# A change to a kernel

A Trainium2 kernel in Tile. Each change is traced through the code before it is run; then its result is given, and at the end why.

## The inputs

From the reference program:

~~~python
D_MODEL = 1024
BATCH = 1
SEQ = 1024
DEPTH = 2
N_A = DEPTH // 2
N_B = DEPTH - N_A
CHUNK = 128
D_GATE = D_MODEL
N_GROUPS = 8
GROUP_DIM = D_GATE // N_GROUPS
N_HEADS = 8
HEAD_DIM = 64
V_DIM = 2 * HEAD_DIM
QK_WIDTH = N_HEADS * 2 * HEAD_DIM
V_WIDTH = N_HEADS * V_DIM
Q_BLOCK = 128
D_FF = int(math.ceil(8 * D_MODEL / 3 / 256) * 256)
EPS = 1e-6
kernel_name = "yoco_gmlp_diffattn_alibi_swiglu"
_drawn_inputs = setup_inputs
def setup_inputs(seed: int = 0) -> dict:
    key = jax.random.key(seed)
    ks = jax.random.split(key, 20)
    f32 = jnp.float32
    def w(k, shape, fan_in):
        return jax.random.normal(k, shape, f32) * (fan_in ** -0.5)
    def gain(k, shape):
        return 1.0 + 0.05 * jax.random.normal(k, shape, f32)
    return {
        "x": jax.random.normal(ks[0], (BATCH, SEQ, D_MODEL), f32),
        "a_norm": gain(ks[1], (N_A, D_MODEL)),
        "a_w_in": w(ks[2], (N_A, D_MODEL, 2 * D_GATE), D_MODEL),
        "a_v_norm": gain(ks[3], (N_A, D_GATE)),
        "a_w_sp": w(ks[4], (N_A, N_GROUPS, CHUNK, CHUNK), CHUNK),
        "a_b_sp": 1.0 + 0.1 * jax.random.normal(ks[5], (N_A, N_GROUPS, CHUNK), f32),
        "a_w_out": w(ks[6], (N_A, D_GATE, D_MODEL), D_GATE),
        "ffn_norm": gain(ks[7], (DEPTH, D_MODEL)),
        "ffn_w_gu": w(ks[8], (DEPTH, D_MODEL, 2 * D_FF), D_MODEL),
        "ffn_w_down": w(ks[9], (DEPTH, D_FF, D_MODEL), D_FF),
        "kv_norm": gain(ks[10], (D_MODEL,)),
        "kv_w": w(ks[11], (D_MODEL, QK_WIDTH + V_WIDTH), D_MODEL),
        "b_norm": gain(ks[12], (N_B, D_MODEL)),
        "b_w_q": w(ks[13], (N_B, D_MODEL, QK_WIDTH), D_MODEL),
        "b_lambda": 0.1 * jax.random.normal(ks[14], (N_B, 4, HEAD_DIM), f32),
        "b_subln": gain(ks[15], (N_B, V_DIM)),
        "b_w_o": w(ks[16], (N_B, V_WIDTH, D_MODEL), V_WIDTH),
        "final_norm": gain(ks[17], (D_MODEL,)),
    }
def setup_inputs(seed=0):
    import zlib
    import numpy as np
    out = dict(_drawn_inputs(seed))
    spreads = {}
    factors = {'b_norm': 2.912}
    for name, (base, spread) in spreads.items():
        noise = np.random.default_rng([zlib.crc32(name.encode()), seed]).standard_normal(out[name].shape)
        drawn = base * np.exp(spread * noise) if base else spread * noise
        out[name] = __import__('jax').numpy.asarray(drawn.astype(out[name].dtype))
    for name, factor in factors.items():
        out[name] = (out[name] * factor).astype(out[name].dtype)
    return out
~~~

## The kernel

This version passes the check below. Parts that the changes do not touch are left out, as marked.

~~~python
import math
from contextlib import ExitStack, contextmanager
import concourse.bass as bass
import concourse.tile as tile
from concourse import mybir
from concourse.masks import make_identity
from concourse._compat import with_exitstack
F32 = mybir.dt.float32
F32R = mybir.dt.float32r
BF16 = mybir.dt.bfloat16
AF = mybir.ActivationFunctionType
ALU = mybir.AluOpType
PSUM = bass.MemoryType.PSUM
P = 128
D = 1024
S = 1024
KD = D // P
# ... lines 18 to 20 left out
H = 8
EPS = 1e-6
BIG = 3.0e38
# ... lines 24 to 26 left out
class Tensor:
# ... lines 28 to 33 left out
    def _keep(self, i):
        if self.kept is not None:
# ... lines 36 to 38 left out
    def note(store, name, i):
        store.setdefault(name, []).append(i.ins)
    @contextmanager
    def keep(self, store, name):
        before = self.kept
        if name:
            self.kept = store.setdefault(name, [])
        yield
        self.kept = before
    def order(self, store, names):
        line = [i for n in names for i in store[n]]
        info = mybir.DependencyInfo(mybir.DependencyClass.NoSync, mybir.DependencyReason.DATA)
        for a, b in zip(line, line[1:]):
            self.tc.add_manual_dep(b, a.name, info, reason="order of issue")
@with_exitstack
def trunk(ctx, tc, out, x, a_norm, w_z, w_u, gv, w_spT, b_sp, w_out, ffn_norm, w_gu, w_down,
          kv_norm, w_k, w_v, b_norm, w_q, b_lambda, b_subln, w_o, final_norm):
    nc = tc.nc
    V, A, G = nc.vector, nc.scalar, nc.gpsimd
    T = Tensor(tc, nc.tensor)
    def pool(stack, name, bufs=1, **kw):
        return stack.enter_context(tc.tile_pool(name=name, bufs=bufs, reuse_waits="tile", **kw))
    def right(stack, name, bufs=1):
        return pool(stack, name, bufs, side="right")
    const = ctx.enter_context(tc.tile_pool(name="const", bufs=1))
    right(ctx, "even").tile([P, 8], F32, name="even")
# ... lines 65 to 75 left out
    A.activation(junk[:, :1], mhalf, AF.Gelu_apprx_tanh)
# ... lines 77 to 84 left out
    def new_x(src=None):
        ts = [xs.tile([P, D], F32, name="x", tag="xs") for _ in range(NT)]
        ts = ts[4:] + ts[:4]
        for t in range(NT):
            if src is not None:
                nc.sync.dma_start(out=ts[t], in_=src[t])
        return ts
    def rstd_of(ss, scale, name):
        m = sm.tile([P, 1], F32, name=name + "_m", tag="s_m")
        V.tensor_scalar(m, ss, scale, EPS, ALU.mult, ALU.add)
# ... lines 95 to 99 left out
    class Norm:
        def __init__(self, c, acc, sq):
            self.c, self.n, self.acc, self.sq, self.parts = c, c.stop - c.start, acc, sq, []
        def add(self, x, last=False):
            part = self.acc if not self.parts else self.sq()
            A.activation(part, x[:, self.c], AF.Square)
# ... lines 106 to 109 left out
        def finish(self, col, row, name=None):
            nt = self.n // P
            with T.keep(line, name and name + ("col",)):
                for j in range(nt):
                    for i, p in enumerate(self.parts):
# ... lines 115 to 117 left out
            if name:
                T.note(line, name + ("mean",), i)
            r = sm.tile([P, 4], F32, name="nr4")
            marks["pow"] = G.tensor_tensor(r[:, :nt], m[:, :nt], mhalf.broadcast_to([P, nt]), op=ALU.pow).ins
            with T.keep(line, name and name + ("row",)):
                for j in range(nt):
                    T.transpose(row[:, j * P:j * P + P], r[:, j:j + 1].broadcast_to([P, P]), ident)
            return r
    def scale(x, c, row, gain=None):
        n = c.stop - c.start
        if gain is None:
            return V.tensor_tensor(x[:, c], x[:, c], row[:, :n], op=ALU.mult)
        return V.scalar_tensor_tensor(x[:, c], x[:, c], gain, row[:, :n], ALU.mult, ALU.mult)
    def split(hi, lo, src):
        A.copy(hi, src)
        return V.tensor_tensor(lo, src, hi.bitcast(F32), op=ALU.subtract)
    def new_hT(*pools):
        hi, lo = [], []
        for h in range(2):
            hp = pools[h % len(pools)]
            hi.append(hp.tile([P, KD, 512], F32R, name="hT_hi", tag="hT"))
            lo.append(hp.tile([P, KD, 512], F32R, name="hT_lo", tag="hT"))
        return hi, lo
    class Pieces:
        def __init__(self, raw_pool, raw_tag, w_pools, pattern):
            self.raw, self.raw_tag, self.w, self.pattern, self.n = raw_pool, raw_tag, w_pools, pattern, 0
        def __call__(self, ap, gain=None, raw=None, parts=1):
            if raw is None:
                raw = self.raw.tile([P, 1024], F32, name="raw", tag=self.raw_tag)
            for c in (slice(0, 512), slice(512, 1024)) if parts == 2 and gain is None else (slice(0, 1024),):
# ... lines 148 to 150 left out
            hi = p.tile([P, 1024], F32R, name="w_hi")
            lo = p.tile([P, 1024], F32R, name="w_lo")
            if gain is None:
                for i in range(parts):
                    c = slice(i * 1024 // parts, (i + 1) * 1024 // parts)
                    split(hi[:, c], lo[:, c], raw[:, c])
            elif gain.shape[1] == 2:
                for k in range(2):
                    c = slice(k * 512, k * 512 + 512)
                    A.activation(hi[:, c], raw[:, c], AF.Copy, scale=gain[:, k:k + 1])
                    i = V.scalar_tensor_tensor(lo[:, c], raw[:, c], gain[:, k:k + 1], hi[:, c].bitcast(F32), ALU.mult, ALU.subtract)
                    T.note(line, ("vlo", self.n), i)
            else:
                v = raw.rearrange("p (k c) -> p k c", c=P)
                G.tensor_tensor(v, v, gain.unsqueeze(2).broadcast_to([P, KD, P]), op=ALU.mult)
                for i in range(parts):
                    c = slice(i * 1024 // parts, (i + 1) * 1024 // parts)
                    split(hi[:, c], lo[:, c], raw[:, c])
            return hi, lo
    def mm3(ps, terms, name=None):
        n = len(terms)
        for i, ((ah, al), (bh, bl)) in enumerate(terms):
# ... lines 173 to 176 left out
    line = {}
    def proj_rows(mmp, hT, get_piece, ncb, post, name, skip=0):
        hi, lo = hT
        for cb in range(ncb):
            ws = [get_piece(cb, kp) for kp in range(4)]
            for t in range(0 if cb else skip, NT):
                h, c = t // 4, slice((t % 4) * P, (t % 4) * P + P)
                ps = mmp.tile([P, 512], F32, name="mm")
                terms = []
                for k in range(KD):
                    wh, wl = ws[k // 2]
                    cs = slice((k % 2) * 512, (k % 2) * 512 + 512)
                    terms.append(((hi[h][:, k, c], lo[h][:, k, c]), (wh[:, cs], wl[:, cs])))
                mm3(ps, terms, (name, cb, t))
                post(cb, t, ps)
    x_v = x.rearrange("(k p) s -> k p s", p=P)
    out_v = out.rearrange("(k p) s -> k p s", p=P)
    fgains = []
    xscr = [tc.dram_tile([NT, P, D], F32, name=f"xscr{i}") for i in range(4)]
    ascr = [tc.dram_tile([7, NF // 2, P, 512], F32, name=f"ascr{i}") for i in range(2)]
    vscr = tc.dram_tile([H, P, NT, 2 * P], F32R, name="vscr")
    oscr = tc.dram_tile([2, P, H, S], F32R, name="oscr")
    def ffn_up(entry, layer, ascr):
        with ExitStack() as st:
            xt = entry.xt
# ... lines 202 to 231 stand in the diff
                    names.insert(i, ("sum", 1, 1, m))
                T.order(line, names)
            else:
                T.order(line, [("outlo", 2, 0), ("sum", 0, 0, 0), ("sum", 0, 0, 1), ("outlo", 2, 1), ("sum", 0, 0, 2), ("sum", 0, 0, 3), ("outlo", 2, 2)])
                wl = lambda i: ("outlo", 6, i)
                sc = lambda k: ("scale", 0, 0, k)
                sm_ = lambda m: ("sum", 0, 1, m)
                b = lambda n, k: ("lo", 0, n, k)
# ... lines 240 to 253 stand in the diff
                A.copy(near, src)
                A.copy(w[:, 0], src)
                T.note(line, name, V.tensor_tensor(w[:, 1], near, w[:, 0].bitcast(F32), op=ALU.subtract))
                return w
            def multiply(ps, w, b, start, name):
                for k in range(4):
                    with T.keep(line, name + (k,)):
                        T.matmul(ps, w[:, 0, k], hi[b][:, k], start=start and k == 0, stop=False, skip_group_check=not start)
                        T.matmul(ps, w[:, 0, k], lo[b][:, k], start=False, stop=False, skip_group_check=not start)
                        T.matmul(ps, w[:, 1, k], hi[b][:, k], start=False, stop=k == 3, skip_group_check=not start)
            def snap(name, src, bufs=1):
                r = op.tile([P, 512], F32, name=name, bufs=bufs)
                A.copy(r, src)
                return r
            def sums(j, gu):
                raw = (raw1 if n_raw[0] % 2 else raw0).tile([P, 2, 2, 4, P], F32, name="graw")
# ... lines 270 to 276 stand in the diff
                return a11, a12, a22, s1, s2, s3, s4
            def sum4(j, gu, a12, s2, s4):
                T.note(line, ("S4", layer, j, gu), G.tensor_tensor(s4, a12, s2, op=ALU.subtract))
            def store(j, g, u, place=None):
                (G if j else V).tensor_tensor(g, g, u, op=ALU.mult)
                if place is not None:
                    nc.sync.dma_start(out=ascr[place, j], in_=g)
            def store_sums(j, a11, a12, a21, a22, room):
                s1, s2, s3, s4 = room
                for to, x, y, op_, place in ((s1, a12, a22, ALU.add, 1), (s2, s1, a11, ALU.subtract, 2), (s3, a11, a12, ALU.subtract, 4),
                                             (s4, a21, s2, ALU.subtract, 3)):
                    G.tensor_tensor(to, x, y, op=op_)
                    nc.sync.dma_start(out=ascr[place, j], in_=to)
            def unit(gu, res):
# ... lines 291 to 296 stand in the diff
                yield
# ... lines 298 to 315 stand in the diff
            SUMS = {}
            def finer(n):
                src = [xt[k + (4 if n == "B21" else 0)][:, h0] for k in range(4)]
                halves = lambda t: t.rearrange("p (k c) -> p k c", k=2)
                names = iter(("c211", "c121", "c210", "c211"))
                f, o = {}, {}
                def room(i):
                    f[i] = halves(xt[i][:, h1] if n == "B21" else op.tile([P, 512], F32, name=next(names)))
                def total(i, x, y):
                    for k in range(2):
                        T.note(line, ("f", layer, n), G.tensor_tensor(f[i][:, k], x(k), y(k), op=ALU.subtract))
                def parts(i):
                    t = xs.tile([P, 2, 2, 256], F32R, name="fine", tag="xs")
                    split(t[:, 0], t[:, 1], f[i])
                    o[i] = t[:, 0], t[:, 1]
                q0, q1 = slice(0, 256), slice(256, 512)
                for i in range(3):
                    room(i)
                total(0, lambda k: src[k][:, q1], lambda k: src[k][:, q0])
                total(2, lambda k: src[k + 2][:, q1], lambda k: src[k][:, q1])
                total(1, lambda k: src[k + 2][:, q1], lambda k: f[0][:, k])
                if n == "T4":
                    parts(0)
                room(3)
                total(3, lambda k: src[k + 2][:, q0], lambda k: f[1][:, k])
                for i in range(n == "T4", 4):
                    parts(i)
                q = lambda k, c: (hi[n][:, k, c], lo[n][:, k, c])
                SUMS[n] = {1: q(slice(0, 2), q0), 2: q(slice(2, 4), q0), 3: q(slice(2, 4), q1), 5: o[0], 6: o[1], 7: o[2], 4: o[3]}
            class Finer:
                def __init__(self, j, n, ag, au, ends):
# ... lines 347 to 349 left out
                    a11, a12, a21, a22 = (t[:, i:i + 2] for t in (ag, au) for i in (0, 2))
                    self.s1 = ps["s1"].tile([P, 2, P], F32, name="s1")
                    G.tensor_tensor(self.s1, a21, a22, op=ALU.add)
                    w = weight(ag, ("w", layer, j, n, 1))
                    self.w = {1: w[:, :, 0:2], 2: w[:, :, 2:4]}
                    G.tensor_tensor(a21, a11, a21, op=ALU.subtract)
                    G.tensor_tensor(a11, self.s1, a11, op=ALU.subtract)
                    G.tensor_tensor(a12, a12, a11, op=ALU.subtract)
                def weights(self, i):
                    if i == 5:
                        self.w[5] = weight(self.s1, ("w", layer, self.j, self.n, 5))
# ... lines 361 to 363 left out
                def mul(self, i):
                    ps, start = self.ps[i], i == 1 or i == 2 and self.n == "B21"
# ... lines 366 to 372 left out
            def pair(j):
                c0, c1 = slice(0, 256), slice(256, 512)
                A_ = [sums(j, gu) for gu in range(2)]
                Z, X = ([mmp[i].tile([P, 512], F32, name="mm") for _ in range(n)] for i, n in ((0, 1), (2, 2)))
                W = mmp[0].tile([P, 2, 256], F32, name="mm")
                Z.append(mmp[0].tile([P, 512], F32, name="mm"))
                def product(ps, src, b, gu, start):
                    multiply(ps, weight(src, ("w", layer, j, gu, b)), b, start, (layer, j, gu, b))
# ... lines 381 to 383 left out
                product(X[0], a11g, "B11", 0, True)
                c11g = snap("c110", X[0], 2)
                product(Z[0], s1g, "T1", 0, True)
                c22g = snap("c220", Z[0])
                sum4(j, 0, a12g, s2g, s4g)
                product(X[0], s2g, "T2", 0, False)
                c12g = snap("c120", X[0])
                product(X[1], a11u, "B11", 1, True)
                c11u = snap("c111", X[1])
                product(X[0], s3g, "T3", 0, False)
                add(c22g, X[0])
                product(Z[0], s4g, "B22", 0, False)
                add(c12g, Z[0])
                product(Z[1], s1u, "T1", 1, True)
                c22u = snap("c221", Z[1])
                sum4(j, 1, a12u, s2u, s4u)
                if j == 1:
                    finer("B21")
                    finer("T4")
                fa = Finer(j, "B21", a12g, a12u, (W[:, 0], W[:, 1]))
                add(c11g[:, c0], fa.mul(1))
                add(c11g[:, c0], fa.mul(2))
                fb = Finer(j, "T4", a22g, a22u, (X[0][:, c0], X[1][:, c0]))
                x = fb.mul(1)
                fb.mul(2)
                c21g = snap("c210", X[0])
                add(c21g[:, c0], x)
                product(X[1], s2u, "T2", 1, False)
                c12u = snap("c121", X[1])
                c21u = op.tile([P, 512], F32, name="c211")
                if j == 1:
                    names = [("d", layer, "T4", 3), ("f", layer, "B21")] + [(s, layer, 1, 0) for s in ("S1", "S2", "S3")]
                    T.order(line, names + [("S1", layer, 1, 1), ("S4", layer, 1, 0), ("f", layer, "T4")])
                for f, cg, cu in ((fa, c11g, c11u), (fb, c21g, c21u)):
                    f.weights(5)
                    z = f.mul(5)
                    if f is fa:
                        add(cu[:, c1], z)
                    else:
                        A.copy(cu[:, c1], z)
# ... lines 424 to 427 left out
                for c in (c11g, c21g, c22g, c12g):
                    A.activation(c, c, AF.Silu)
                product(X[1], s3u, "T3", 1, False)
                add(c22u, X[1])
                for f, cg, cu in ((fa, c11g, c11u), (fb, c21g, c21u)):
                    f.weights(7)
                    x = f.mul(7)
                    if f is fa:
                        both = cu.rearrange("p (i c) -> p i c", i=2)
                        V.tensor_tensor(both, both, x.unsqueeze(1).broadcast_to([P, 2, 256]), op=ALU.add)
                    else:
                        A.copy(cu[:, c0], x)
                        add(cu[:, c1], x)
                    x = f.mul(4)
                    if f is fa:
                        add(cu[:, c0], x)
                add(c21u, X[1])
                store(j, c11g, c11u, 0)
                store(j, c22g, c22u, 6)
                store(j, c21g, c21u, 5)
                product(Z[1], s4u, "B22", 1, False)
                add(c12u, Z[1])
                store(j, c12g, c12u)
                store_sums(j, c11g, c12g, c21g, c22g, (c22u, c12u, c11u, c21u))
# ... lines 452 to 458 stand in the diff
                    names += [(layer, 0, gu, b, k) for k in range(4)]
# ... lines 460 to 485 stand in the diff
            for c in (c11, c22, c12):
                A.activation(c, c, AF.Silu)
            c21 = op.tile([P, 512], F32, name="c210")
            A.activation(c21, X, AF.Silu)
            store(0, c11, d11, 0)
            store(0, c22, d22, 6)
            store(0, c12, d12)
            store(0, c21, X1, 5)
            d21 = op.tile([P, 512], F32, name="c211")
            store_sums(0, c11, c12, c21, c22, (d22, d12, d11, d21))
            for j in range(1, NF // 2):
                pair(j)
    class Steps:
        def __init__(self, half, *parts):
            self.at, self.tiles = [], []
            for pool, name, n in parts:
                t = pool.tile([P, n, 512], F32, name=name, tag=name)
                self.at += [(t, i) for i in range(n)]
            assert len(self.at) == half
        def __getitem__(self, i):
            t, k = self.at[i]
            return t[:, k]
        def load(self, src, cuts):
            i = 0
            for n in cuts:
                t, k = self.at[i]
                assert self.at[i + n - 1] == (t, k + n - 1)
                r = nc.sync.dma_start(out=t[:, k:k + n], in_=src(i, i + n).rearrange("n p c -> p n c"))
                i += n
                yield r
    def ffn_down(layer, ascr, xscr, ending):
        half = NF // 2
        with ExitStack() as st:
            def home(side, name, floats=None, bufs=1):
                p = side(st, f"d{name}{layer}", bufs)
                if floats is not None:
                    p.tile([P, floats], F32, name="pad")
                return p
            if layer:
# ... lines 525 to 527 left out
                w2_p, a0_p = home(pool, "w2"), home(pool, "a0")
                ca_p, cw_p = home(pool, "ca", bufs=3), home(pool, "cw", bufs=3)
                w2b_p, a0b_p = home(pool, "w2b"), home(pool, "a0b")
                a1_p, w4_p = home(right, "a1"), home(right, "w4")
            else:
                w2_p, a0_p, w2b_p, a0b_p = (home(pool, n) for n in ("w2", "a0", "w2b", "a0b"))
# ... lines 534 to 536 left out
                np_, a1_p = home(right, "dn", bufs=2), home(right, "a1")
                home(right, "epad", 2048)
                cw_p, ca_p = home(right, "cw", bufs=3), home(right, "ca", bufs=3)
            W2 = Steps(half, (w2_p, "w2", 5), (w2b_p, "w2b", 6))
            A0 = Steps(half, (a0_p, "a0", 5), (a0b_p, "a0b", 6))
            A1, W3, W4 = (Steps(half, (p, n, half)) for p, n in ((a1_p, "a1"), (w3_p, "w3"), (w4_p, "w4")))
            psp = [[pool(st, f"dps{i}{m}{layer}", 1, space=PSUM) for m in range(4)] for i in range(2)]
# ... lines 544 to 547 left out
            def load(to, src, cuts=(5, 3, 3)):
                return list(to.load(src, cuts))[-1]
            def split(p, src, name, o=None):
                o = p.tile([P, 2, 512], F32R, name="cut") if o is None else o
                A.copy(o[:, 0], src)
                T.note(line, name + ("lo",), V.tensor_tensor(o[:, 1], src, o[:, 0].bitcast(F32), op=ALU.subtract))
                return o
            def operands(acts, ws, name, keep=()):
                return [(split(ca_p, acts[i], name, *keep[2 * i:2 * i + 1]), split(cw_p, ws[i], name, *keep[2 * i + 1:2 * i + 2]))
                        for i in range(half)]
            def multiply(ps, ops, start, c=slice(0, 512), whole=None, name=None):
                n = len(ops)
                whole = n if whole is None else whole
                order = [(i, m) for i in range(whole) for m in range(4)] + [(i, m) for m in range(4) for i in range(whole, n)]
                for at, (i, m) in enumerate(order):
# ... lines 563 to 568 left out
            def product(ps, acts, ws, start, name, then=None, whole=None):
                name = ("product", layer, name)
                ops = operands(acts, ws, name)
                if then is not None:
                    to, x, y = then
                    for i in range(half):
                        s = V.tensor_tensor(to[i], x[i], y[i], op=ALU.subtract)
                        T.order({0: [line[name + ("lo",)][2 * i + 1], s.ins]}, [0])
                multiply(ps, ops, start, whole=whole, name=name)
            def add(ps, half, cb, c=slice(0, 512), after=None, name=None):
                for m in range(4):
                    d = xt[cb * 4 + m][:, half * 512 + c.start:half * 512 + c.stop]
                    i = V.tensor_tensor(d, d, ps[m][:, c], op=ALU.add)
                    if name:
                        T.note(line, ("add", layer, name, m), i)
# ... lines 584 to 590 left out
            with tc.issue_after(load(W4, weight(1, 1)).ins):
                xt = new_x(xscr)
            X = four(psp[0])
            product(X, A0, W2, True, 0, (W2, W3, W2))
            load(A0, act(2))
            add(X, 0, 0)
            Z = four(psp[1])
            product(Z, A1, W2, True, 1, (W2, W4, W2))
            load(A1, act(3))
            add(Z, 1, 1)
            product(X, A0, W2, False, 2, (W3, W4, W3))
            load(A0, act(5))
            add(X, 0, 1)
            product(Z, A1, W4, False, 3)
            load(W4, weight(1, 0))
            load(A1, act(4))
            end = ending(xt, np_, psp[1], a1_p)
            note = lambda half, q=None: lambda k: end.add(half, k, q)
            add(Z, 0, 1, after=note(0), name=3)
            Y = four(psp[1])
            product(Y, A0, W4, True, 4, (W4, W4, W2))
            T.order({0: line["add", layer, 3, 0] + line["product", layer, 4, "lo"][2:3]}, [0])
            add(Y, 0, 0, after=note(0))
            end.finish(0)
            product(X, A1, W3, False, 5, whole=half - 2)
            load(A1, act(6))
            add(X, 1, 1, after=note(1), name=5)
            keep = []
            if layer:
                for p, name, n in ((w2_p, "w2", 2), (w2b_p, "w2b", 3), (a0_p, "a0", 2), (a0b_p, "a0b", 3), (w3_p, "w3", 5), (more_p, "more", 1)):
# ... lines 621 to 623 left out
            T.order({0: line["add", layer, 5, 0] + line["operands", layer, "lo"][2 + 2 * layer:3 + 2 * layer]}, [0])
# ... lines 625 to 628 left out
            end.scale(0)
            for q, c in enumerate(end.cols):
                multiply(X, ops, False, c, 0 if q else half - 3, ("down", layer, q))
                add(X, 1, 0, c, note(1, q), ("last", q))
                if q:
                    end.scale(q)
                end.finish(1 + q)
            end.scale(len(end.cols))
            if layer:
# ... lines 638 to 645 left out
                T.order(line, names)
                T.order(line, [("operands", 1, "lo")] + adds(0) + adds(1))
                first = line["dscale", 1]
                T.order({0: line["acc", 1, 1, 2] + first[:2] + line["down", 1, 2, "mean"] + first[2:] + line["dscale", 2]}, [0])
            return xt
    class Ending:
        def __init__(self, xt, pool, psum, place, layer, cols, spill=None, gain=None):
            self.xt, self.psum, self.place, self.layer, self.cols, self.spill, self.gain = xt, psum, place, layer, cols, spill, gain
# ... lines 654 to 662 left out
        def add(self, half, k, q=None):
            norms = self.norms[1:] if half else self.norms[:1]
            for j in range(len(norms)) if q is None else [q]:
                n = norms[j]
                if self.spill is not None:
                    marks["spill"] = nc.sync.dma_start(out=self.spill[k, :, n.c], in_=self.xt[k][:, n.c]).ins
                last = half and (k == 3 or len(self.cols) > 1 and k < 4)
                i = n.add(self.xt[k], "part" if k == 3 and q and q == len(self.cols) - 1 else last)
                if half and i:
                    T.note(line, ("acc", self.layer, j, k), i)
            if half == 0 and k == 3:
                marks["first"] = marks.get("spill")
        def finish(self, i):
            banks = (1, 2) if i == 1 and self.spill is None else (0, 3)
            cp, self.rows[i] = (self.psum[b].tile([P, 512], F32, name="dn", tag="d") for b in banks)
            self.norms[i].finish(cp, self.rows[i], ("down", self.layer, i))
        def pregain(self, i, ks):
            for k in ks:
                x = self.xt[k][:, self.norms[i].c]
                A.activation(x, x, AF.Copy, scale=self.gain[:, k:k + 1])
        def scale(self, i):
            c, row = self.norms[i].c, self.rows[i]
            n = c.stop - c.start
            own = () if i else range(NT)
            if self.spill is None and i:
                own = (6, 7)
            if own:
                near = self.sq() if self.spill is not None else self.pool.tile([P, 512], F32, name="near", bufs=1)
                A.copy(near[:, :n], row[:, :n])
            y = self.y[i - 1][:, :, :n] if self.gain is not None and i else None
            for k in range(NT):
                x = self.xt[k][:, c]
                to = x if y is None else y[:, k]
                if k in own:
                    T.note(line, ("gscale", self.layer, i, k), G.tensor_tensor(to, x, near[:, :n], op=ALU.mult))
                elif self.gain is None:
                    V.tensor_tensor(to, x, row[:, :n], op=ALU.mult)
                else:
                    T.note(line, ("dscale", i), V.scalar_tensor_tensor(to, x, self.gain[:, k:k + 1], row[:, :n], ALU.mult, ALU.mult))
                if self.spill is None:
                    if y is None:
                        nc.sync.dma_start(out=out_v[k, :, c], in_=to)
                    elif k % 2:
                        nc.sync.dma_start(out=out_v[k - 1:k + 1, :, c].rearrange("k p s -> p k s"), in_=y[:, k - 1:k + 1])
    class Entry:
        def __init__(self, layer, xt, norms, spill, col, row):
            self.layer, self.xt, self.norms, self.spill, self.col, self.row = layer, xt, norms, spill, col, row
            self.n, self.rows, self.names = [0, 0], {}, []
        def post(self, h, m, ps):
            x = self.xt[m]
            T.note(line, ("sum", self.layer, h, m), V.tensor_tensor(x[:, HALF[h]], x[:, HALF[h]], ps, op=ALU.add))
# ... lines 714 to 716 left out
            if self.n[h] == KD:
                T.note(line, ("acc", self.layer, h), i)
        def finish(self, h):
            self.rows[h] = self.row(h)
            self.norms[h].finish(self.col(h), self.rows[h], (f"x{self.layer}", h))
        def scale(self, k, h):
            T.note(line, ("scale", self.layer, h, k), scale(self.xt[k], HALF[h], self.rows[h], fgains[self.layer][:, k:k + 1]))
            return self.xt[k][:, HALF[h]]
    first = ExitStack()
    with ExitStack() as front:
        hp = [right(front, f"hT{h}", 2) for h in (1, 0)][::-1]
        rowp = pool(first, "row0", 2, space=PSUM)
        mmp = pool(front, "mm0", 4, space=PSUM)
        scp = pool(front, "sc0", 1, space=PSUM)
# ... lines 731 to 739 left out
        xt = new_x()
        def load_x(k, h):
            nc.sync.dma_start(out=xt[k][:, HALF[h]], in_=x_v[k, :, HALF[h]])
        def split_x(k, h):
            A.activation(hT[0][h][:, k], xt[k][:, HALF[h]], AF.Copy, scale=ag[:, k:k + 1])
            V.scalar_tensor_tensor(hT[1][h][:, k], xt[k][:, HALF[h]], ag[:, k:k + 1], hT[0][h][:, k].bitcast(F32), ALU.mult, ALU.subtract)
        warm = scp.tile([P, 4, 2, P], F32, name="sc")
# ... lines 747 to 758 left out
        for k in range(KD):
            norms[0].add(xt[k])
        rz, rrow = [], gp.tile([P, S], F32, name="rrow")
        def rows_of(h):
            c, r = (rowp.tile([P, 512], F32, name="row") for _ in range(2))
            rz.append(norms[h].finish(c, r))
            A.copy(rrow[:, HALF[h]], r)
        rows_of(0)
        for k in range(KD):
            load_x(k, 1)
            split_x(k, 1)
            norms[1].add(xt[k])
# ... lines 771 to 779 left out
        sp = gp.tile([P, H, 2, P], F32R, name="sp")
        split(sp[:, :, 0], sp[:, :, 1], wsp_raw.rearrange("p (g c) -> p g c", c=P))
        z = [zp.tile([P, 4, D], F32, name="z") for _ in range(2)]
        def spatial(h):
            for g in range(H):
# ... lines 785 to 787 left out
                split(vh, vl, z[h][:, :, gs])
                ps = scp.tile([P, 4, 2, P], F32, name="sc")
                for j in range(4):
                    T.matmul(ps[:, j], vh[:, j], sp[:, g], start=True, stop=False)
                    T.matmul(ps[:, j], vl[:, j], sp[:, g], start=False, stop=True)
# ... lines 793 to 795 left out
        def post_z(cb, t, ps):
            h, cs = t // 4, slice(cb * 512, cb * 512 + 512)
            zt = z[h][:, t % 4]
            A.activation(zt[:, cs], ps, AF.Gelu_apprx_tanh, scale=rz[h][:, t % 4:t % 4 + 1])
            if cb:
# ... lines 801 to 806 left out
                V.tensor_scalar(zt, zt, mv[:, 0:1], r, ALU.subtract, ALU.mult)
# ... lines 808 to 822 left out
        def both_halves(w, act, post):
            order = (4, 5, 6, 7, 0, 1, 2, 3)
            kept = {}
            for h in range(2):
                for n, m in enumerate(order if not h else (3, 2, 1, 0, 7, 6, 5, 4)):
# ... lines 828 to 834 left out
        def post_u(h, g, ps):
# ... lines 836 to 838 left out
            A.activation(u, u, AF.Gelu_apprx_tanh)
            G.tensor_tensor(z[h][:, :, gs], z[h][:, :, gs], u.rearrange("p (j c) -> p j c", c=P), op=ALU.mult)
        both_halves(w_u, hT, post_u)
        A.activation(junk[:, :1], z[1][:, 0, S - P:S - P + 1], AF.Silu)
# ... lines 843 to 850 left out
        tr = lambda h: rowp.tile([P, 512], F32, name="row")
        to_ffn = Entry(0, xt, norms, xscr[0], tr, tr)
# ... lines 853 to 857 left out
        def operands(name, left, right_):
            ops = []
            for i in range(4):
                o = [wp.tile([P, 2, 512], F32R, name=n) for n in ("w_hi", "w_lo")]
                for t, src in zip(o, (left[i], right_[i])):
                    T.note(line, ("outlo", name, i), split(tokens(t[:, 0]), tokens(t[:, 1]), src))
                ops.append(o)
            return ops
        def product(ps, ops, start, name, whole=4):
            order = [(i, m) for i in range(whole) for m in range(4)] + [(i, m) for m in range(4) for i in range(whole, 4)]
            for at, (i, m) in enumerate(order):
                act, wt = ops[i]
                ms = slice(m * P, m * P + P)
                with T.keep(line, ("out", name, at // 4)):
                    T.matmul(ps[m], wt[:, 0, ms], act[:, 0], start=start and i == 0, stop=False, skip_group_check=not start)
                    T.matmul(ps[m], wt[:, 0, ms], act[:, 1], start=False, stop=False, skip_group_check=not start)
                    T.matmul(ps[m], wt[:, 1, ms], act[:, 0], start=False, stop=i == 3, skip_group_check=not start)
        def four():
            s = scp.tile([P, 2, 512], F32, name="sc")
            r = [rowp.tile([P, 512], F32, name="row") for _ in range(2)]
            return r[0], s[:, 0], s[:, 1], r[1]
        def part(ps, h, cb):
            for m in range(4):
                x = xt[4 * cb + m][:, HALF[h]]
# ... lines 882 to 885 left out
        def combine(engine, to, x, y, op=ALU.subtract, after=None):
            for i in range(4):
                o = engine.tensor_tensor(to[i], x[i], y[i], op=op)
                if engine is G:
                    T.note(line, "outsum", o)
                if after is not None:
                    T.order({0: line["outlo", after, i][-1:] + [o.ins]}, [0])
        X = [mmp.tile([P, 512], F32, name="mm") for _ in range(4)]
        product(X, operands(0, a[0], b[0]), True, 0)
        ops = operands(1, a[2], b[2])
        part(X, 0, 0)
        Y = four()
        product(Y, ops, True, 1, 2)
# ... lines 899 to 902 left out
        whole(Y, 0, 0)
        Z = four()
        product(Z, ops, True, 2)
        combine(V, a[0], a4, a[0], after=2)
        combine(V, b[0], b[3], b4, after=2)
        ops = operands(3, a[0], b[0])
        part(Z, 1, 1)
        product(X, ops, False, 3)
# ... lines 911 to 914 left out
        product(Z, ops, False, 4, 2)
        combine(G, b[3], b[2], b[0])
        T.order(line, ["outsum"])
        ops = operands(5, a[1], b[1])
        whole(Z, 0, 1)
        to_ffn.finish(0)
        product(X, ops, False, 5, 2)
        ops = operands(6, a[3], b[3])
        whole(X, 1, 1)
        product(X, ops, False, 6, 2)
# ... lines 925 to 927 left out
        for i, n in enumerate(("col", "row")):
            names.insert(names.index(("out", 5, 1 + i)) + 1, ("x0", 0, n))
# ... lines 930 to 932 left out
    xt = ffn_down(0, ascr[0], xscr[0], lambda *a: Ending(*a, 0, [slice(0, 512)], spill=xscr[1]))
    second = ExitStack()
    po_p = pool(second, "po", 1, space=PSUM)
    with ExitStack() as mid:
        hp = (pool(mid, "hTa", 2), right(mid, "hTb", 2))
        wq_p = right(mid, "wqk", 4)
        kvg = col(kv_norm, KD, "kvg")
        bg = col(b_norm, KD, "bg")
        with ExitStack() as att:
            mmp = pool(att, "mm1", 2, space=PSUM)
            trp = pool(att, "tr1", 2, space=PSUM)
            scp = pool(att, "sc1", 3, space=PSUM)
            xn = new_hT(*hp)
            with ExitStack() as st:
                wva = pool(st, "wva", 4)
                rawp = pool(st, "rawv", 2)
                piece = Pieces(rawp, "raw", [wva, pool(st, "wvb", 2)], (0, 0, 0, 0, 1, 1))
# ... lines 950 to 978 left out
            for j in range(2):
                V.tensor_tensor_reduce(out=lam4[:, 256:320], in0=lam4[:, j * 128:j * 128 + 64], in1=lam4[:, j * 128 + 64:j * 128 + 128],
                                       scale=1.0, scalar=0.0, op0=ALU.mult, op1=ALU.add, accum_out=ls[:, j:j + 1])
# ... lines 982 to 1026 left out
            def get_w(h, kind):
                if h < H and (h, kind) not in weights:
                    src, g = ((w_k, kvg), (w_q, bg))[kind]
# ... lines 1030 to 1048 left out
            class Block:
# ... lines 1050 to 1055 left out
                        Block.shared[h, self.half] = (op.tile([P, 4, P], F32, name="on"), sm.tile([P, 4], F32, name="s0"),
                                                      sm.tile([P, 4], F32, name="so"))
                    self.on4, self.s0, self.so = Block.shared[h, self.half]
                def scores(self, m):
                    K, _, Q = heads[self.h]
# ... lines 1061 to 1069 left out
                    if m == 0:
                        self.s1 = sm.tile([P, 1], F32, name="s1", tag="s_s1")
# ... lines 1072 to 1077 left out
                    for a, b in cuts:
                        n = max(b - a, 256)
                        ps = scp.tile([P, 512], F32, name="sc")
# ... lines 1081 to 1083 left out
                        V.tensor_tensor_reduce(out=Em[:, a:b], in0=ps[:, :b - a], in1=bias[:, S - L + a:S - L + b],
                                               scale=-1.0, scalar=BIG if nm is None else nm,
# ... lines 1086 to 1234 left out
            xt = new_x()
# ... lines 1236 to 1307 left out
~~~

## The check

Each version is built for the chip and then run in the instruction-level simulator with its race detector on. The run must end, and the outputs must be finite and agree with the reference within bounds. A version can fail by a data race, a semaphore race, a deadlock, NaN or inf, wrong values, a read of memory that it has not written, or a refusal by the build. The simulator fills memory that was never written with NaN and refuses most reads of bytes that still belong to an earlier tile. Tile gives a tile its slot at its first write; tiles of one tag take their slots in the order in which the code first writes them, while other ready work may be reordered; a deadlock over slots is found when the kernel is built.

## Change 1, to the kernel above

~~~diff
--- before.py
+++ after.py
@@ -202,30 +202,41 @@
             order = (("B11", "T1", "T2", "T3", "B22", "S", "w1", "s1"), ("s", "T4", "B21", "raw0", "raw1"))
             if layer:
                 order = (("w1", "raw1", "raw0", "B11", "T1", "T2", "T3", "B21", "S"), ("T4", "s", "B22", "w2", "s1"))
-            ps = {n: (pool, right)[side](st, f"g{n}{layer}", {"w1": 4, "w2": 2}.get(n, 1)) for side in range(2) for n in order[side]}
+            ps = {n: (pool, right)[side](st, f"g{n}{layer}", {"w1": 5 if layer else 6, "w2": 2}.get(n, 1)) for side in range(2) for n in order[side]}
             w1, op, sp, raw1, raw0 = (ps[n] for n in ("w1", "s", "S", "raw1", "raw0"))
             mmp = [pool(st, f"gmm{n}{layer}", 2, space=PSUM) for n in "ZYX"]
             hi, lo = {}, {}
             for n in ("B11", "B21", "T1", "T2", "B22", "T3", "T4"):
                 p = ps[n]
-                hi[n] = p.tile([P, 4, 512], F32R, name=n + "h")
+                if n != "T4":
+                    hi[n] = p.tile([P, 4, 512], F32R, name=n + "h")
                 lo[n] = p.tile([P, 4, 512], F32R, name=n + "l")
-            def put(n, k, src):
-                T.note(line, ("lo", layer, n, k), split(hi[n][:, k], lo[n][:, k], src))
+            early = ps["T4"].tile([P, 4, 4, P], F32, name="early", tag="T4h")
+            def put(n, k, src, near=None):
+                if near is not None:
+                    A.copy(near, src)
+                A.copy(hi[n][:, k], src)
+                src = src if near is None else near
+                T.note(line, ("lo", layer, n, k), V.tensor_tensor(lo[n][:, k], src, hi[n][:, k].bitcast(F32), op=ALU.subtract))
             h0, h1 = HALF
             def difference(name, to, a, b):
                 T.note(line, ("d", layer) + name, (V if name == ("T2", 3) else G).tensor_tensor(to, a, b, op=ALU.subtract))
                 return to
             sources = {
-                "B11": lambda k: entry.scale(k, 0), "B21": lambda k: entry.scale(k + 4, 0), "B22": lambda k: xt[k + 4][:, h1],
+                "B11": lambda k: entry.scale(k, 0), "B21": lambda k: entry.scale(k + 4, 0), "B22": lambda k: entry.scale(k + 4, 1),
                 "T1": lambda k: difference(("T1", k), xt[k][:, h0], entry.scale(k, 1), xt[k][:, h0]),
-                "T2": lambda k: difference(("T2", k), xt[k][:, h0], entry.scale(k + 4, 1), xt[k][:, h0]),
+                "T2": lambda k: difference(("T2", k), xt[k][:, h0], xt[k + 4][:, h1], xt[k][:, h0]),
                 "T3": lambda k: difference(("T3", k), xt[k][:, h1], xt[k + 4][:, h1], xt[k][:, h1]),
                 "T4": lambda k: difference(("T4", k), xt[k][:, h0], xt[k + 4][:, h0], xt[k][:, h0])}
+            n_raw, n_stage = [0], [0]
+            spare = pool(st, "spare", 1, space=PSUM) if layer else None
+            def stage():
+                n_stage[0] += 1
+                return spare.tile([P, 512], F32, name="near") if layer and n_stage[0] % 2 else entry.row(0)
             with tc.high_priority(offset=AHEAD):
-                for n in ("B11", "B21", "T1", "T2"):
+                for n in ("B11", "B21", "B22", "T1", "T2"):
                     for k in range(4):
-                        put(n, k, sources[n](k))
+                        put(n, k, sources[n](k), stage() if n[0] == "T" else None)
             if layer:
                 names = [("scale", 1, 0, k) for k in range(KD)] + [("lo", 1, n, k) for n in ("B11", "B21") for k in range(4)]
                 for i, m in zip((3, 7, 11, 14, 17), range(3, KD)):
@@ -240,14 +251,9 @@
                 T.order(line, [wl(0), wl(1), sm_(4), sm_(5), sc(0), sm_(6), sc(1), sm_(7), sc(2), sc(3), wl(2), wl(3), sc(4), sc(5),
                                b("B11", 0), b("B11", 1), sm_(0), sc(6), b("B11", 2), sm_(1), sc(7), b("B11", 3), sm_(2),
                                b("B21", 0), sm_(3), b("B21", 1), ("acc", 0, 1), b("B21", 2), b("B21", 3)])
-            n_raw, n_stage = [0], [0]
-            spare = pool(st, "spare", 1, space=PSUM) if layer else None
-            def stage():
-                n_stage[0] += 1
-                return spare.tile([P, 512], F32, name="near") if layer and n_stage[0] % 2 else entry.row(0)
             def weight(src, name):
                 w = (ps["w2"] if layer and name[-1] == "B22" else w1).tile([P, 2, *src.shape[1:]], F32R, name="wg")
-                if name[1] == layer and name[2] == 0:
+                if name[1] == layer and name[2] == 0 and name[-1] not in ("T3", "T4"):
                     T.note(line, name, split(w[:, 0], w[:, 1], src))
                     return w
                 near = stage().rearrange("p (k c) -> p k c", c=P)[:, :src.shape[1]]
@@ -270,7 +276,8 @@
                 n_raw[0] += 1
                 nc.sync.dma_start(out=raw.rearrange("p a b k c -> p (a b k c)"), in_=w_gu[layer, j, gu])
                 a11, a12, a21, a22 = raw[:, 0, 0], raw[:, 0, 1], raw[:, 1, 0], raw[:, 1, 1]
-                s4, s3, s2, s1 = (sp.tile([P, 4, P], F32, name=n) for n in ("S4", "S3", "S2", "S1"))
+                s4, s3, s2, s1 = (sp.tile([P, 4, P], F32, name=n) if j or not gu else early[:, i]
+                                  for i, n in enumerate(("S4", "S3", "S2", "S1")))
                 T.note(line, ("S1", layer, j, gu), G.tensor_tensor(s1, a21, a22, op=ALU.add))
                 T.note(line, ("S2", layer, j, gu), G.tensor_tensor(s2, s1, a11, op=ALU.subtract))
                 T.note(line, ("S3", layer, j, gu), G.tensor_tensor(s3, a11, a21, op=ALU.subtract))
@@ -291,6 +298,7 @@
                 def product(ps, src, b, start):
                     multiply(ps, weight(src, ("w", layer, 0, gu, b)), b, start, (layer, 0, gu, b))
                 a11, a12, a22, s1, s2, s3, s4 = sums(0, gu)
+                sum4(0, gu, a12, s2, s4)
                 Z, Y, X = (p.tile([P, 512], F32, name="mm") for p in mmp)
                 product(X, a11, "B11", True)
                 c11 = snap(f"c11{gu}", X, 2 - gu)
@@ -298,18 +306,18 @@
                 product(Y, a12, "B21", True)
                 T.note(line, ("c11", layer, 0, gu), V.tensor_tensor(c11, c11, Y, op=ALU.add))
                 yield
+                product(Y, s4, "B22", True)
+                c12 = snap(f"c12{gu}", Y)
+                yield
                 product(Z, s1, "T1", True)
                 c22 = snap(f"c22{gu}", Z)
-                sum4(0, gu, a12, s2, s4)
+                T.note(line, ("c12", layer, 0, gu), V.tensor_tensor(c12, c12, Z, op=ALU.add))
                 yield
                 product(X, s2, "T2", False)
-                c12 = snap(f"c12{gu}", X)
+                V.tensor_tensor(c12, c12, X, op=ALU.add)
                 yield
                 product(X, s3, "T3", False)
                 V.tensor_tensor(c22, c22, X, op=ALU.add)
-                yield
-                product(Z, s4, "B22", False)
-                V.tensor_tensor(c12, c12, Z, op=ALU.add)
                 yield
                 product(X, a22, "T4", False)
                 res += [c11, c12, X, c22]
@@ -452,7 +460,7 @@
             g, u = [], []
             first = [unit(0, g), unit(1, u)]
             names = entry.names
-            for b in ("B11", "B21", "T1", "T2"):
+            for b in ("B11", "B21", "B22", "T1", "T2"):
                 for gu in range(2):
                     with tc.high_priority(offset=2 * AHEAD):
                         next(first[gu])
@@ -460,26 +468,25 @@
             for n, at in zip(("col", "row"), ((1, "B11", 0), (1, "B11", 2)) if layer else ((1, "B11", 1), (1, "B11", 3))):
                 names.insert(names.index((layer, 0, *at)) + 1, (f"x{layer}", 1, n))
             T.order(line, names)
-            for n in ("T3", "B22", "T4"):
+            for n in ("T3", "T4"):
+                if n == "T4":
+                    hi[n] = ps[n].tile([P, 4, 512], F32R, name=n + "h", tag="T4h")
                 for k in range(4):
-                    put(n, k, sources[n](k))
+                    put(n, k, sources[n](k), stage())
                 for gu in range(2):
                     next(first[gu], None)
-            names = [("scale", layer, 1, k) for k in range(4)] + [("w", layer, 0, 0, "T1")]
-            for k in range(4):
-                names += [("lo", layer, "T1", k), ("scale", layer, 1, k + 4)]
-            names.insert(-1, ("w", layer, 0, 1, "T1"))
-            names += [("w", layer, 0, 0, "T2"), ("lo", layer, "T2", 0), ("d", layer, "T2", 3), ("lo", layer, "T2", 1)]
-            names += [("c11", layer, 0, 0), ("lo", layer, "T2", 2), ("lo", layer, "T2", 3)]
-            names += [("w", layer, 0, 1, "T2"), ("c11", layer, 0, 1)]
-            for n in ("T3", "B22", "T4"):
-                names += [("w", layer, 0, 0, n)] + [("lo", layer, n, k) for k in range(4)] + [("w", layer, 0, 1, n)]
+            sc, lo_, w = (lambda k: ("scale", layer, 1, k)), (lambda n, k: ("lo", layer, n, k)), (lambda n, gu: ("w", layer, 0, gu, n))
+            names = [w("B22", 0), sc(4), sc(5), lo_("B22", 0), sc(6), lo_("B22", 1), sc(7), lo_("B22", 2), sc(0), lo_("B22", 3), sc(1), w("B22", 1),
+                     sc(2), sc(3), ("c11", layer, 0, 0), w("T1", 0)] + [lo_("T1", k) for k in range(4)]
+            names += [("c11", layer, 0, 1), w("T1", 1), w("T2", 0)] + [lo_("T2", k) for k in range(3)] + [("d", layer, "T2", 3), lo_("T2", 3)]
+            names += [("c12", layer, 0, 0), w("T2", 1), ("c12", layer, 0, 1)]
+            for n in ("T3", "T4"):
+                names += [lo_(n, k) for k in range(4)] + [w(n, 0), w(n, 1)]
             T.order(line, names)
-            names = [("d", layer, "T1", k) for k in range(4)]
-            names += [("S1", layer, 0, 1)]
-            names += [("d", layer, "T2", k) for k in range(3)] + [("S2", layer, 0, 1)]
-            names += [("d", layer, "T3", k) for k in range(4)] + [("S3", layer, 0, 1), ("S4", layer, 0, 1)]
-            T.order(line, names + [("d", layer, "T4", k) for k in range(4)])
+            names = [("S1", layer, 0, 1), ("S2", layer, 0, 1), ("S4", layer, 0, 0), ("S4", layer, 0, 1)]
+            names += [("d", layer, "T1", k) for k in range(4)] + [("d", layer, "T2", k) for k in range(3)]
+            names += [("S3", layer, 0, 1)] + [("d", layer, n, k) for n in ("T3", "T4") for k in range(4)]
+            T.order(line, names)
             if not layer:
                 T.order({0: line["outsum"][:12] + line["S1", 0, 0, 0]}, [0])
             (c11, c12, X, c22), (d11, d12, X1, d22) = g, u
~~~

### Trace

1. Hunks in order.
   - Pool `w1`: 4 slots become 6 (layer 0) or 5 (layer 1).
   - `hi["T4"]` is deferred, and `early` [P,4,4,P] takes its tag `T4h`. `put` gains `near`.
   - `B22` now does `entry.scale(k + 4, 1)`, and T2 reads the scaled `xt`.
   - `stage` and `spare` move up, and the T1/T2 puts use `stage()`.
   - `weight` stages T3 and T4 too.
   - `sums` uses `early` for j=0, gu=1.
   - `unit` runs `sum4` first, puts B22 third into `Y`, and builds `c12` from Y, Z and X.
   - Loops, vector order and GpSimd order are rewritten.

2. Arithmetic of `c12` and `c22`. Before, `c12` = X(B11+T2) + Z(T1+B22). After, it is a snapshot of Y(B22), plus Z(T1), plus X(B11+T2): the same sum. `c22` stays Z(T1) + X(B11+T2+T3). Z now gets only T1, and the B22 restart writes Y alone. X is read by `V.tensor_tensor(c12, c12, X...)` before T3 writes it again, a tracked dependence.

3. Y is reused: `product(Y, s4, "B22", True)` after `c11 += Y`. Does the restart destroy B21 before it is read? The add reads the same tile earlier in the code, so the matmul waits for it. The Trainium skill says that a `first_mm` clears the bits over the bank and the output is overwritten, so B22 starts clean. The flag is True, as needed.

4. Scaling. Is each `xt[k][:, h1]` scaled once and before use? B22 scales k = 4..7, T1 scales k = 0..3. T2 reads `xt[k + 4][:, h1]` after B22's code, and T3 uses the scaled halves. T2's `b` operand is the T1 result, as before. Eight scales in all, none twice.

5. Generator steps. Sections are B11, B21, B22, T1, T2, then T3, T4. The first loop makes five `next` calls per unit with matching names; the second makes two. After the T3 add one `yield` remains, then T4. The names `("c12", layer, 0, gu)` and `("w", layer, 0, gu, "T4")` are noted before the final `T.order`.

6. `early` against `hi["T4"]`. Sizes: 4·4·128·4 = 8192 B and 4·512·4 = 8192 B, one tag, one slot. `early` holds S4, S3, S2, S1 of gu=1. Readers: B22 (S4), T1 (S1), T2 (S2), T3 (S3). `hi["T4"]` is created when n is "T4", after `next(first[1])` did T3. Its T4 product reads `a22` from raw, not `early`. GpSimd order places S3(0,1) before every T3 and T4 difference; vector order places w(T3,1) before lo(T4,0). No reader of `early` needs T4, so the slot is released.

7. Each S plane is written before it is read: S1 and S2 first, then S4, and S3 after the T2 differences. S4 needs only `a12` and S2. S4(0,0) needs S2(0,0), which the order does not place later.

8. Could the new staging close a cycle? Layer 0 draws `stage()` from `rowp` with two slots, and half 1's column and row use the same tag. The second normalization's column matmuls and row transposes are placed in tensor order after (0,0,1,"B11",1) and (…,3). If w(B11, gu=1) used a staged tile, it would follow the T1 stages in code and the circle would close. The test is `name[2] == 0`, and the name is ("w", layer, j, gu, b): index 2 is j, not gu. So for j=0 the B11, B21, B22, T1 and T2 weights take `split` without a stage. The circle does not exist.

9. Stage order by hand: T1 k=0..3, T2 k=0..3, T3 k=0..3, w(T3,0), w(T3,1), T4 k=0..3, w(T4,0), w(T4,1). Vector order: sc(4)…sc(3), lo(T1,0..3), lo(T2,0..3), lo(T3), w(T3,0), w(T3,1), lo(T4), w(T4). These agree. T1,0 can take the column's slot; T1,1 needs the row's slot or T1,0's, and every scale reading the row stands before lo(T1,0). Layer 1 alternates `spare` with `entry.row(0)`; its row pool is in left-out lines, but all scales likewise precede lo(T1,0).

10. Vector against tensor order. B22 gu=0 waits for c11(0,0), which follows w(B22,1), sc(3) and lo(B22,3); none needs a later product. B22 gu=1 waits for c11(0,1), after w(T1,0) and lo(T1,3); w(T1,0) is the seventh `wg` tile in layer 0 and needs B11 gu=0 done, the first product. w(T2,1) follows c12(0,0), which needs T1 gu=0, whose weight and lo's stand before. c12(0,1) needs T1 gu=1, whose w(T1,1) is earlier. Middle: w(T3,0) is tile 11, reusing B22 gu=0's slot. Last: w(T4,1), tile 14, needs T1 gu=1 done. In layer 1 B22 lies in `w2` with two slots; T1 gu=1 is the sixth tile of five and reuses B11 gu=0's slot. All point backward.

11. GpSimd order: S1(0,1), S2(0,1), S4(0,0), S4(0,1), then the T1 differences, which need sc(0..3). The sums need only raw loads, which use `raw0` and `raw1` in turn. w(B22,0), first in vector order, needs S4(0,0), ahead of anything that needs a scale.

12. Legality of `put` with `near`: the scalar engine writes F32 to PSUM; the vector engine reads one PSUM operand and one SBUF operand. The Trainium skill allows one PSUM tensor input. GpSimd touches only SBUF here. `near` is [P,512], equal to the source half.

13. Space: one `wg` tile is 2·4·128·4 = 4096 B, so layer 0 grows by 8 KiB and layer 1 by 4 KiB; `early` adds nothing. Layer 1 also holds 8 KiB of `w2` that layer 0 lacks, so after the change layer 0 has 24 KiB of weight slots, as layer 1 had in the passing version. Layer 1 rises to 28 KiB. Some pools and constants are in left-out lines, so the total cannot be formed.

14. Weighing. The riskiest new access is the deferred `hi["T4"]` over `early`, closed by w(T3,1) before lo(T4,0) and by the code place of the T3 `next`. The staging circle is closed by index 2 being j. What remains open is layer 1's 4 KiB. The forecast is a pass.

Verdict before the run: it passes the check (chance of passing: 77 in 100).

### Result

The version passed the check. It also gave the right result on a Trainium2 chip.

## Why change 1 passed

A near version deadlocked:

~~~text
DeadlockException: Deadlock detected!
Tile graw_2822 (needed by I-2823, InstDMACopy from kernel.py::275) is waiting for a slot of tag 'graw' (without tag= or offset=, a tile's tag is its name) of pool 'graw00' (bufs=1); all of that tag's slots are held by graw_2497.
Tile graw_2831 (needed by I-2832, InstDMACopy from kernel.py::275) is waiting for a slot of tag 'graw' (without tag= or offset=, a tile's tag is its name) of pool 'graw10' (bufs=1); all of that tag's slots are held by graw_2527.
[cut]
~~~

From that version to this one:

~~~diff
--- before.py
+++ after.py
@@ -209,6 +209,8 @@
             for n in ("B11", "B21", "T1", "T2", "B22", "T3", "T4"):
                 p = ps[n]
-                hi[n] = p.tile([P, 4, 512], F32R, name=n + "h")
+                if n != "T4":
+                    hi[n] = p.tile([P, 4, 512], F32R, name=n + "h")
                 lo[n] = p.tile([P, 4, 512], F32R, name=n + "l")
+            early = ps["T4"].tile([P, 4, 4, P], F32, name="early", tag="T4h")
             def put(n, k, src, near=None):
                 if near is not None:
@@ -275,5 +277,6 @@
                 nc.sync.dma_start(out=raw.rearrange("p a b k c -> p (a b k c)"), in_=w_gu[layer, j, gu])
                 a11, a12, a21, a22 = raw[:, 0, 0], raw[:, 0, 1], raw[:, 1, 0], raw[:, 1, 1]
-                s4, s3, s2, s1 = (sp.tile([P, 4, P], F32, name=n) for n in ("S4", "S3", "S2", "S1"))
+                s4, s3, s2, s1 = (sp.tile([P, 4, P], F32, name=n) if j or not gu else early[:, i]
+                                  for i, n in enumerate(("S4", "S3", "S2", "S1")))
                 T.note(line, ("S1", layer, j, gu), G.tensor_tensor(s1, a21, a22, op=ALU.add))
                 T.note(line, ("S2", layer, j, gu), G.tensor_tensor(s2, s1, a11, op=ALU.subtract))
@@ -467,4 +470,6 @@
             T.order(line, names)
             for n in ("T3", "T4"):
+                if n == "T4":
+                    hi[n] = ps[n].tile([P, 4, 512], F32R, name=n + "h", tag="T4h")
                 for k in range(4):
                     put(n, k, sources[n](k), stage())
~~~

The easiest break is GpSimd's order: `("S1", layer, 0, 1), ("S2", layer, 0, 1)` come before `("S4", layer, 0, 0)`. Pool `S` has one slot per name, since `.get(n, 1)` gives 1. If gu=1 used the tags S1 to S4, S1(0,1) would wait for gu=0's S1, which is released only after w(T1,0) reads it. The vector order puts `w("B22", 0)` first and `w("T1", 0)` after it, and w(B22,0) reads S4(0,0), which GpSimd runs after S1(0,1). That is a circle.

`early[:, i]` breaks it: gu=1 at j=0 gets its own room, so S1(0,1) waits for no reader of gu=0. `early` borrows the slot of tag `T4h`; `hi["T4"]` is created only when `n == "T4"`, after the T3 products, so nothing that empties `early` waits for T4.

The near version lacks just these lines. Its message names `graw_2822` and `graw_2831` waiting for `graw_2497` and `graw_2527` in `graw00` and `graw10`, which are raw0 and raw1 of layer 0. Those raw tiles are likely held by the stuck first units; the printed part of the message does not name the S tiles. The rule on slots comes from the code and the message.

The trace in hindsight. Step 6 decided most: it showed that `early` and `hi["T4"]` share a slot safely. Step 11 saw that w(B22,0) needs S4(0,0), and step 7 that S1 and S2 go first, but neither asked what the one-slot tags S1 to S4 would have done with S1(0,1) standing before S4(0,0); so the purpose of `early` was not stated. Step 11's "The sums need only raw loads" holds only because of `early`. Step 13 rested on left-out pools; the build settles that layer 1's 28 KiB of weight slots fits. Step 9 left layer 1's row pool open; the pass settles that no deadlock arises there.

To carry over. When a change reorders one engine's work so that a second unit's sums precede a first unit's, check each single-slot tag they share: the second's first write waits for the first's last reader, and that reader may stand behind the reordered work.
